# A change to a kernel

A Trainium2 kernel in raw Bass. Each change is traced through the code before it is run; then its result is given, and at the end why.

## The inputs

From the reference program:

~~~python
D_MODEL = 1024
BATCH = 1
SEQ = 512
DEPTH = 1
NSA_HEADS = 8
NSA_KV_GROUPS = 2
NSA_GROUP = NSA_HEADS // NSA_KV_GROUPS
NSA_HEAD_DIM = 64
ROPE_DIM = NSA_HEAD_DIM // 4
ROPE_THETA = 500000.0
CMP_BLOCK = 32
CMP_STRIDE = 16
CMP_HIDDEN = 256
SLC_BLOCK = 64
SLC_TOPK = 16
WINDOW = 512
Q_BLOCK = 128
RET_HEADS = 4
RET_QK_DIM = 128
RET_V_DIM = 256
RET_CHUNK = 128
RET_ROPE_THETA = 10000.0
D_FF = 2816
CONV_WIDTH = 3
EPS = 1e-6
NEG = -1e30
NSA_Q_W = NSA_HEADS * NSA_HEAD_DIM
NSA_KV_W = NSA_KV_GROUPS * NSA_HEAD_DIM
RET_QK_W = RET_HEADS * RET_QK_DIM
RET_V_W = RET_HEADS * RET_V_DIM
IN_SPLITS = (NSA_Q_W, 6 * NSA_KV_W, 3 * NSA_HEADS, RET_QK_W, RET_QK_W, RET_V_W, RET_V_W, 2 * D_MODEL)
IN_PROJ_W = sum(IN_SPLITS)
DEPTH_2 = 2
CHUNK = 64
PLE_DIM = 256
MIX_WIDTH = D_MODEL // 2
POOL_WINDOWS = (2, 4, 8, 16)
POOL_GROUPS = len(POOL_WINDOWS)
POOL_GROUP_DIM = MIX_WIDTH // POOL_GROUPS
ATTN_HEADS = 4
ATTN_HEAD_DIM = MIX_WIDTH // (2 * ATTN_HEADS)
N_BRANCHES = 3
def setup_inputs(seed=0):
    out = dict(first_inputs(seed))
    for name, value in second_inputs(seed + 1).items():
        if name != "x":
            out[name + "_2"] = value
    return out
def setup_inputs(seed=0):
    import zlib
    import numpy as np
    out = dict(_drawn_inputs(seed))
    spreads = {}
    factors = {'cmp_pe_k': 200.0,
     'cmp_pe_v': 8.0,
     'ret_gn_w': 6.121,
     'norm_ffn_w': 2.694,
     'ffn_conv_b': 4.808,
     'lam_k1_2': 5.075,
     'norm_ple_g_2': 3.775}
    for name, (base, spread) in spreads.items():
        noise = np.random.default_rng([zlib.crc32(name.encode()), seed]).standard_normal(out[name].shape)
        drawn = base * np.exp(spread * noise) if base else spread * noise
        out[name] = jnp.asarray(drawn.astype(out[name].dtype))
    for name, factor in factors.items():
        out[name] = (out[name] * factor).astype(out[name].dtype)
    return out
~~~

## The kernel

This version passes the check below. Parts that the changes do not touch are left out, as marked.

~~~python
from contextlib import ExitStack, contextmanager
import numpy as np
import concourse.bass as bass
from concourse import mybir
F32 = mybir.dt.float32
F32R = mybir.dt.float32r
ALU = mybir.AluOpType
ACT = mybir.ActivationFunctionType
AX = mybir.AxisListType
P = 128
S = 512
QT = S // P
D = 1024
KD = D // P
NEG = -1e30
EPS = 1e-6
UNIT = 8 * P
BLOCK = 2 * UNIT
LO_PARTS = 4
HEADS, KVG, DH = 8, 2, 64
CMP_BLOCK, CMP_STRIDE, CMP_HIDDEN = 32, 16, 256
NCMP = (S - CMP_BLOCK) // CMP_STRIDE + 1
ROPE_DIM, ROPE_THETA = DH // 4, 500000.0
RH, RDK, RDV, RET_THETA = 4, 128, 256, 10000.0
DFF = 2816
FT = DFF // P
LAYERS = 2
PH = 4
# ... lines 29 to 43 stand in the diff
U_FFN = U_MIX + MIX_UNITS
U_L = U_FFN + sum(2 * c + 8 for c in FFN_CHUNKS)
L_QK, L_MIX, L_MERGE = 4, 12, 28
# ... lines 47 to 52 left out
C1_MIX, C1_FFN, C1_FIN, C1_GN = 0, 8, 16, 24
# ... lines 54 to 62 left out
PAR_N = max(C1_N, C2_N)
K_ID, K_ONE, K_BD, K_CAUSAL, K_CHUNK = 0, 128, 256, 384, 512
# ... lines 65 to 68 left out
SWAP_NSA = [i + 8 if i < 8 else i - 8 if i < 16 else i for i in range(32)]
# ... lines 70 to 75 left out
    def now(self):
        return self.base + self.k
    def due(self, n=1):
        self.k += n
        return self.now()
    def up(self, n=1):
        self.k += n
        return n
# ... lines 84 to 94 left out
def build(nc, stream, xT, tab, decay, rope, par1, par2, pT, out):
    ctx = ExitStack()
    with ctx:
        def sb(name, shape, dt=F32):
            return ctx.enter_context(nc.sbuf_tensor(name, shape, dt))
        def sem(name):
            return ctx.enter_context(nc.semaphore(name))
        bank = [ctx.enter_context(nc.psum_tensor(f"bank{i}", [P, S], F32)) for i in range(2)]
        both = ctx.enter_context(nc.psum_tensor("both", [P, 2 * S], F32))
        bank += [both[:, 0:S], both[:, S:2 * S]]
        bank += [ctx.enter_context(nc.psum_tensor(f"bank{i}", [P, S], F32)) for i in range(4, 8)]
        scores = both[:, :].rearrange("p (e s) -> p e s", e=2)
        b_s0, b_s1, b_cmp, b_o, b_r0, b_r1 = bank[2:8]
        raw = sb("raw", [P, 2, BLOCK])
        w_hi = sb("w_hi", [P, 2, BLOCK], F32R)
        w_lo = sb("w_lo", [P, 2, BLOCK], F32R)
        a_hi = sb("a_hi", [P, KD, S], F32R)
        a_lo = sb("a_lo", [P, KD, S], F32R)
# ... lines 113 to 116 left out
        par = sb("par", [P, PAR_N])
        cst = sb("cst", [P, K_N])
        rstd = sb("rstd", [P, S])
        ssum = sb("ssum", [P, S])
# ... lines 121 to 123 left out
        tile_c = sb("tile_c", [P, S])[:, :]
        prob = sb("prob", [P, 2, S])
        pt = sb("pt", [P, 2, S])
        small = sb("small", [P, 64])
# ... lines 128 to 130 left out
        ones = cst[:, K_ONE:K_ONE + P]
        ones2 = cst[:, K_BD:K_BD + P]
        tile_a, tile_b, tile_d = ta[:, 16:], tb[:, 16:], td[:, 16:]
        eps = small[:, 60:61]
        decay_t = h[:, 0:4, :]
        rope_cn, rope_sn, rope_cr, rope_sr = (h[:, 4 + i, :] for i in range(4))
        def w1(at, n):
            return work[:, at:at + n]
        k_sw = [w1(g * S, S) for g in range(KVG)]
# ... lines 140 to 145 left out
        vc = w1(at + 32, P)
        gn = w1(at + 160, QT * 24).rearrange("p (i c) -> p i c", c=24)
# ... lines 148 to 150 left out
        hid = w1(at + 256, 128).rearrange("p (k c) -> p k c", c=64)
        hidden_rows = (tile_c, tile_b)
# ... lines 153 to 160 left out
        xc = rp[:, 0:992].rearrange("p (m g c) -> p m g c", g=2, c=NCMP)
# ... lines 162 to 166 left out
        hi_done = sem("unit_hi_done")
        lo_done = sem("unit_lo_done")
        unit_done = sem("unit_done")
        evac = sem("unit_evacuated")
# ... lines 171 to 176 stand in the diff
        gains_landed = sem("gains_landed")
        h_tile_ready = sem("h_tile_ready")
        operand_read = sem("operand_read")
        hi_tile_ready = sem("hi_tile_ready")
        x_square_ready = sem("x_square_ready")
# ... lines 182 to 186 left out
        a_tile_ready = sem("a_tile_ready")
        y_tile_ready = sem("y_tile_ready")
        squares_ready = sem("squares_ready")
        square_sum_done = sem("square_sum_done")
        root_ready = sem("root_ready")
        activated = sem("activated")
        to_activate = sem("to_activate")
        to_transpose = sem("to_transpose")
        transposed = sem("transposed")
        gelu_ready = sem("gelu_ready")
# ... lines 197 to 200 left out
        lower_half_copied = sem("lower_half_copied")
        value_rows_copied = sem("value_rows_copied")
        outputs_copied = sem("outputs_copied")
# ... lines 204 to 209 stand in the diff
        probs_ready = sem("probs_ready")
        probs_transposed = sem("probs_transposed")
        probs_copied = sem("probs_copied")
# ... lines 213 to 218 left out
        vector_step = sem("vector_step")
# ... lines 220 to 223 left out
        def conv_unit_slot(j):
            return (j // 2) % 2, slice((j % 2) * UNIT, (j % 2 + 1) * UNIT)
        @block.sync
        def _(sp):
            sp.dma_start(par[:, 0:C1_FFN], par1[:, 0:C1_FFN]).then_inc(first_gain_landed, 16)
            for k in range(KD):
# ... lines 230 to 235 stand in the diff
                    sp.dma_start(raw[:, s], stream[g * 2 + s]).then_inc(landed[s], 16)
            for s in range(2):
                sp.wait_ge(lo_done, (GROUPS * 4 - 2 + 2 * s) * LO_PARTS)
                sp.dma_start(raw[:, s], stream[s]).then_inc(landed[s], 16)
            for s in range(2):
                sp.wait_ge(landed[s], 16 * (GROUPS + 1))
            for n in range(KD):
                sp.wait_ge(h_tile_ready, KD * (LAYERS - 1) + n + 1)
                sp.dma_start(out[:, n, :], h[:, n, :]).then_inc(out_stored, 16)
# ... lines 245 to 267 stand in the diff
            def scale_output(t):
                pool.wait_ge(output_gated, 4 * t + 4)
                pool.wait_ge(root_inverted, t + 1)
                for e, cols in quarters():
                    pool.tensor_tensor(rg[:, e, cols], rg[:, e, cols], ssum[:, cols], ALU.mult)\
# ... lines 273 to 288 left out
        def _(act):
            def hi_part(u0, j):
                g4 = u0 + (j // 4) * 4
                j %= 4
                s, cols = conv_unit_slot(j)
                if j % 2 == 0:
                    act.wait_ge(landed[s], g4 * 4 + 16)
                act.wait_ge(unit_done, g4 + (j + 1))
                act.activation(w_hi[:, s, cols], raw[:, s, cols], ACT.Copy).then_inc(hi_done, 1)
            def ahead(u0, j):
                hi_part(u0, j + 3)
            pre, res = Count(), Count()
            tables = Count(1)
            sump, root = Count(), Count()
            mx, ex = Count(), Count()
            gelu = Count()
            ptp, ptr, pv = Count(), Count(), Count()
            def load_table(func):
                act.wait_ge(table_loaded, tables.now())
                act.activation(small[:, 54:55], small[:, 55:56], func)\
                    .then_inc(table_loaded, tables.up())
            def tile_root(dst, src, scale, load=True, floor=eps):
                if load:
                    load_table(ACT.Sqrt)
                act.wait_ge(square_sum_done, sump.due())
                act.activation(dst, src, ACT.Sqrt, bias=floor, scale=scale)\
                    .then_inc(root_ready, root.up())
            def square(k, scale=1.0):
                act.activation(m[:, k, :], h[:, k, :], ACT.Square, scale=scale).then_inc(x_square_ready, 1)
            def operand_hi(k, gain):
                act.activation(a_hi[:, k, :], h[:, k, :], ACT.Copy, scale=gain).then_inc(hi_tile_ready, 1)
            act.dma_start(raw[:, 0, 0:UNIT], stream[0, :, 0:UNIT]).then_inc(first_unit_landed, 16)
# ... lines 321 to 365 stand in the diff
                    ins = act.activation(dst, src, ACT.Exp, bias=small[:, b:b + 1], scale=last_scale,
                                         accum_out=small[:, b + 4:b + 5])
                ins.then_inc(exp_ready, ex.up())
            def copy_transposed(parts):
                act.wait_ge(values_added, pv.due())
                act.wait_ge(probs_transposed, ptp.due())
                for dst, src in parts:
                    ins = act.activation(dst, src, ACT.Copy)
                ins.then_inc(probs_copied, ptr.up())
            def lower_half():
                act.wait_ge(values_added, pv.now() + 1)
                act.activation(tile_a[0:DH, :], b_o[DH:P, :], ACT.Copy).then_inc(lower_half_copied, 1)
# ... lines 378 to 382 left out
            def value_rows(e, src):
                act.wait_ge(product_ready, rps.now())
                act.activation(rv[:, :, e * P:(e + 1) * P], src[:, :].rearrange("p (a f) -> p a f", f=P),
                               ACT.Copy).then_inc(value_rows_copied, 1)
# ... lines 387 to 541 left out
        def _(pe):
            pe.sem_inc(unit_done, 4)
            pe.sem_inc(values_added, 1)
            a_rdy, y_rdy = Count(), Count()
            sums, sump = Count(), Count()
            tin, tout = Count(), Count()
            cx, cp = Count(), Count()
# ... lines 549 to 551 left out
            def product(dst, w, rhs_hi, rhs_lo, nk, first=None, start=True, stop=True, ks=None, read=None):
                s, c0 = w
                for k in (range(nk) if ks is None else ks):
                    if first is not None:
                        first(k)
                    cols = slice(c0 + k * P, c0 + (k + 1) * P)
# ... lines 558 to 564 left out
            def unit(u0, j, lag, dsts, rhs, nk, first=None, start=True, stop=True, read=None):
                s, cols = conv_unit_slot(j)
                pe.wait_ge(lo_done, u0 * LO_PARTS + (j + 1) * LO_PARTS)
                pe.wait_ge(evac, u0 + (j + 5 - lag))
                hi, lo = rhs
                for o, dst in enumerate(dsts):
                    ins = product(dst, (s, cols.start + o * nk * P), hi, lo, nk,
                                  first if o == 0 else None, start, stop, read=read)
                ins.then_inc(unit_done, 1)
            def a_op(n=S):
                return (lambda k: a_hi[:, k, :]), (lambda k: a_lo[:, k, :])
            def y_op(at=0):
                return (lambda k: y_hi[:, at + k, :]), (lambda k: y_lo[:, at + k, :])
            def next_a(k):
                pe.wait_ge(a_tile_ready, a_rdy.due())
            def next_y(k):
                pe.wait_ge(y_tile_ready, y_rdy.due())
            def square_sum(dst=None, w=None, src=None):
                pe.wait_ge(squares_ready, sums.due())
                pe.matmul((b_r1 if dst is None else dst)[:, :], ones if w is None else w,
                                  ssum[:, :] if src is None else src, start=True, stop=True)\
                                      .then_inc(square_sum_done, sump.up())
            def transposes(dst, src, n=QT):
# ... lines 588 to 590 left out
                ins.then_inc(transposed, tout.up())
            pe.wait_ge(ones_landed, 16)
            def simple(u0, j, banks=2, first=None, nk=8):
                unit(u0, j, banks, [bank[j % banks][:, :]], a_op(), nk, first)
            def bank4(j):
                return bank[(j + 2) % 4][:, :]
            def result_transposes(u0, j, dst, src):
                pe.wait_ge(evac, u0 + (j + 5))
# ... lines 599 to 629 stand in the diff
                    pe.matmul(dst, x_hi, w_hi[:, s, w], start=q == 0 and k == 0, stop=False)
                    pe.matmul(dst, x_lo, w_hi[:, s, w], start=False, stop=False)
                    ins = pe.matmul(dst, x_hi, w_lo[:, s, w], start=False, stop=q == 3 and k == 3)
                ins.then_inc(unit_done, 1)
# ... lines 634 to 640 stand in the diff
            def compress(kv):
                pe.wait_ge(hidden_ready, kv + 1)
                w2 = par[:, C1_W2 + kv * 128:C1_W2 + (kv + 1) * 128].rearrange("p (k d) -> p k d", d=DH)
                for g in range(KVG):
                    for k in range(2):
                        hc = hid[:, k, g * NCMP:(g + 1) * NCMP]
                        if kv == 0:
                            ins = pe.matmul(b_r0[g * DH:(g + 1) * DH, 0:NCMP], w2[:, k, :], hc,
                                            start=k == 0, stop=k == 1)
                        else:
# ... lines 651 to 667 stand in the diff
                pe.wait_ge(query_turned, KVG * (t + 1))
                def ret_scores(a, dst):
                    pe.matmul(dst[:, 0:S - a * P], rk[:, a * P:(a + 1) * P], rq[:, a * P:S],
                                     start=True, stop=True).then_inc(product_ready, rps.up())
                def ret_transposes(dst, src):
# ... lines 673 to 684 left out
                def attention_scores(j):
                    g, i = j // QT, j % QT
                    n = (i + 1) * P
                    rows = slice(g * DH, (g + 1) * DH)
                    cols = slice(i * P, (i + 1) * P)
# ... lines 690 to 695 left out
                def attention_transposes(j):
                    pe.wait_ge(probs_ready, prb.due())
                    for a in range(j % QT + 1):
                        pe.transpose(b_s0[:, a * P:(a + 1) * P], prob[:, 0, a * P:(a + 1) * P], ident)
                        pe.transpose(b_s1[:, a * P:(a + 1) * P], prob[:, 1, a * P:(a + 1) * P], ident)
                    pe.transpose(b_cmp[0:NCMP, 0:P], pc[:, 0:NCMP], ident)\
# ... lines 702 to 707 stand in the diff
                    pe.matmul(b_o[0:DH, col], vc[:, g * DH:(g + 1) * DH], ptc, start=True, stop=False,
                              skip_group_check=True)
                    for a in range(i + 1):
                        for half in range(2):
                            rows = slice(half * DH, (half + 1) * DH)
                            ins = pe.matmul(b_o[rows, col], v_sw[g][:, a, rows], pt[:, half, a * P:(a + 1) * P],
                                            start=half == 1 and a == 0, stop=a == i, skip_group_check=True)
                    ins.then_inc(values_added, pv.up())
                def retention_products(j):
# ... lines 717 to 730 left out
                    if j == 5:
                        pe.wait_ge(product_read, rfree.due())
                        pe.wait_ge(value_rows_copied, 2 * t + 2)
                        ret_values(0, b_r0)
                        ret_values(1, b_r1)
                    if j == 6:
                        pe.wait_ge(outputs_copied, 2 * t + 2)
                        pe.wait_ge(retention_input_ready, rin.due())
# ... lines 739 to 744 stand in the diff
                        attention_transposes(j)
                attention_scores(0)
                for j in range(RET_UNITS):
                    unit(u0, j, 2, [bank[j % 2][:, :]], a_op(), 8, lambda k, j=j: beside(j, k))
                    if j == 7:
                        square_sum()
# ... lines 751 to 758 left out
            def together(u0, ways, late, rhs, nk, first, lags=()):
                hi, lo = rhs
                for part in (range(nk - late), range(nk - late, nk)):
                    for j in range(ways):
                        s, cols = conv_unit_slot(j)
                        if part[0] == 0:
                            pe.wait_ge(lo_done, u0 * LO_PARTS + (j + 1) * LO_PARTS)
                            pe.wait_ge(evac, u0 + (j + 5 - (lags[j] if j < len(lags) else 4)))
                        ins = product(bank4(j), (s, cols.start), hi, lo, nk, first if j == 0 else None,
                                      ks=part)
                        if part[0] > 0:
                            ins.then_inc(unit_done, 1)
# ... lines 771 to 778 left out
            pairs(U_YA, YA_UNITS, y_op(8), 4, lambda k: pe.wait_ge(attention_out_rounded, KVG * (k + 1)))
# ... lines 780 to 785 left out
            singles(U_MIX, MIX_UNITS, ((lambda k: y_hi[:, merged[k], :]), (lambda k: y_lo[:, merged[k], :])),
                    first=next_y, ways=2, late=4)
# ... lines 788 to 892 left out
        def _(dve):
# ... lines 894 to 906 left out
            def bank4(j):
                return bank[(j + 2) % 4][:, :]
            def leave(u0, j, ins):
                ins.then_inc(evac, 1)
                V.wait_ge(evac, u0 + (j + 5))
            def arrive(u0, j):
                V.wait_ge(vector_step, steps.now())
                V.wait_ge(unit_done, u0 + (j + 5))
            def scaled(dst, src, u0, j):
                arrive(u0, j)
                leave(u0, j, V.tensor_tensor(dst, src, rstd[:, :], ALU.mult))
# ... lines 918 to 926 left out
            def operand_tile(k, g_col):
                g = par[:, g_col + k:g_col + k + 1]
                V.tensor_scalar(a_hi[:, k, :], h[:, k, :], g, None, ALU.mult)\
                    .then_inc(vector_step, steps.up())
                V.wait_ge(vector_step, steps.now())
                V.scalar_tensor_tensor(out=a_lo[:, k, :], in0=h[:, k, :], scalar=g,
                                                in1=a_hi[:, k, :], op0=ALU.mult, op1=ALU.subtract)\
                                                    .then_inc(a_tile_ready, a_rdy.up())
                V.wait_ge(a_tile_ready, a_rdy.now())
            def square_tile(k, last, tmp=tile_a):
# ... lines 937 to 939 left out
                if k:
                    ins = V.tensor_tensor(ssum[:, :], ssum[:, :], tmp, ALU.add)
                    if last:
                        ins.then_inc(squares_ready, sums.up())
                        V.wait_ge(squares_ready, sums.now())
# ... lines 945 to 947 left out
            def rms():
                V.wait_ge(root_ready, root.due())
                V.reciprocal(rstd[:, :], rstd[:, :]).then_inc(vector_step, steps.up())
                V.wait_ge(vector_step, steps.now())
            def rope_in(src, u0, j, swap):
                scaled(tile_a, src, u0, j)
                V.sem_inc(wait_placed, 1)
                V.stream_shuffle(tile_b, tile_a, swap).then_inc(vector_step, steps.up())
            def rope_out(dst, cos, sin):
                V.wait_ge(vector_step, steps.now())
                V.tensor_tensor(tile_b, tile_b, sin, ALU.mult).then_inc(vector_step, steps.up())
                V.tensor_tensor(tile_a, tile_a, cos, ALU.mult).then_inc(vector_step, steps.up())
                V.wait_ge(vector_step, steps.now())
                return V.tensor_tensor(dst, tile_a, tile_b, ALU.add)
            V.memset(small[:, :], 0.0).then_inc(vector_step, steps.up())
# ... lines 963 to 965 left out
            V.memset(vc, 0.0).then_inc(vector_step, steps.up())
            V.memset(ptc, 0.0).then_inc(vector_step, steps.up())
            V.wait_ge(vector_step, steps.now())
# ... lines 969 to 994 stand in the diff
                    .then_inc(vector_step, steps.up())
                V.wait_ge(vector_step, steps.now())
                V.tensor_copy(xc_hi[kv], xc).then_inc(vector_step, steps.up())
                V.wait_ge(vector_step, steps.now())
                V.tensor_tensor(xc_lo[kv], xc, xc_hi[kv], ALU.subtract)\
                    .then_inc(y_tile_ready, y_rdy.up())
                V.wait_ge(y_tile_ready, y_rdy.now())
            def values(j):
# ... lines 1003 to 1044 stand in the diff
                V.wait_ge(scores_ready, score.due())
                diag = scores[:, :, i * P:n]
                V.tensor_tensor(diag, diag, mask.unsqueeze(1).to_broadcast([P, 2, P]), ALU.add)\
                    .then_inc(vector_step, steps.up())
                if cmp:
                    V.tensor_tensor(b_cmp[:, 0:NCMP], b_cmp[:, 0:NCMP],
                                    cst[:, K_CMPA + i * NCMP:K_CMPA + (i + 1) * NCMP], ALU.add)\
# ... lines 1052 to 1095 left out
            def unit_in(t, j):
                u0 = t * RET_UNITS + U_RET
                src = bank[j % 2][:, :]
# ... lines 1099 to 1117 left out
            def attention_out(t, g):
                rows = slice(g * DH, (g + 1) * DH)
# ... lines 1120 to 1131 left out
            def inverse_root(t, quarter):
                if quarter == 0:
                    V.wait_ge(root_ready, root.due())
                cols = slice(quarter * P, (quarter + 1) * P)
# ... lines 1136 to 1143 left out
            def output_lo(t):
                V.wait_ge(output_rounded, 2 * t + 2)
                for e in range(2):
                    V.scalar_tensor_tensor(out=y_lo[:, 2 * t + e, :], in0=rg[:, e, :],
                                           scalar=small[:, 24 + e:25 + e], in1=y_hi[:, 2 * t + e, :],
                                           op0=ALU.mult, op1=ALU.subtract).then_inc(y_tile_ready, y_rdy.up())
                V.wait_ge(y_tile_ready, y_rdy.now())
            def outputs_in(t):
                V.wait_ge(outputs_copied, 2 * t + 2)
                rps.due(2)
                V.tensor_tensor(tile_c, rq, rk, ALU.add).then_inc(retention_input_ready, rin.up())
                V.wait_ge(retention_input_ready, rin.now())
            def slot(t, j):
                last = t - 1 if t > 0 else None
                step_maxima(j)
                if j == 7 and t < RH - 1:
                    next_query(t + 1)
                if j > 0 and j != 6:
# ... lines 1162 to 1168 stand in the diff
                    attention_out(t, 0)
                if last is not None and j == 1:
                    V.wait_ge(output_gated, 4 * last + 4)
                if j == 1:
                    rope_out(rq, rope_cr, rope_sr).then_inc(vector_step, steps.up())
                if j == 2:
                    rope_out(rk, rope_cr, rope_sr).then_inc(retention_input_ready, rin.up())
# ... lines 1176 to 1192 left out
                if j == 7:
# ... lines 1194 to 1201 left out
                    V.tensor_tensor(tile_a, rq, rq, ALU.mult).then_inc(vector_step, steps.up())
                    V.tensor_tensor(ssum[:, :], rk, rk, ALU.mult).then_inc(vector_step, steps.up())
# ... lines 1204 to 1617 left out
def _tables():
# ... lines 1619 to 1624 left out
    half = ROPE_DIM // 2
# ... lines 1626 to 1657 left out
def _unit(w, tiles):
    out = np.zeros((P, 8, P), np.float32)
    for at, (k, n) in enumerate(tiles):
        part = w[k * P:(k + 1) * P, n * P:(n + 1) * P]
        out[:, at, :part.shape[1]] = part
    return out.reshape(P, UNIT)
def _full(w, n, k0=0, nk=8):
    return _unit(w, [(k0 + k, n) for k in range(nk)])
def _cols(w, tiles):
    return np.asarray(w).reshape(tiles, P).T
def _stream(x):
    units = []
    w = x["w_in"][0]
    at = np.cumsum([0, 512, 768, 24, 512, 512, 1024, 1024, 2048])
    q_nsa, kv, g_nsa, q_ret, k_ret, v_ret, g_ret, g_m = (w[:, a:b] for a, b in zip(at[:-1], at[1:]))
    heads = q_nsa.reshape(D, HEADS, DH)
    q_nsa = np.concatenate([heads[:, [t, HEADS // 2 + t]].reshape(D, P) for t in range(4)], axis=1)
    perm = np.concatenate([np.r_[16 * j:16 * j + 16, 64 + 16 * j:80 + 16 * j] for j in range(4)])
    perm = np.concatenate([hd * RDK + perm for hd in range(RH)])
# ... lines 1677 to 1686 stand in the diff
    def two(w, j, nk):
        return _unit(w, [(k, 2 * j + o) for o in range(2) for k in range(nk)])
    rows = x["w_nsa_branch"][0].reshape(HEADS, DH, D)
    w_nsa = np.concatenate([rows[[t, HEADS // 2 + t]].reshape(P, D) for t in range(4)])
    units += [two(w_nsa, j, 4) for j in range(4)]
# ... lines 1692 to 1694 left out
    up, down, t0 = x["w_ffn_up"][0], x["w_ffn_down"][0], 0
# ... lines 1696 to 1734 left out
    for kv, (pe, w2) in enumerate((("cmp_pe_k", "cmp_w2_k"), ("cmp_pe_v", "cmp_w2_v"))):
# ... lines 1736 to 1774 left out
~~~

## The check

Each version is built for the chip and then run in the instruction-level simulator with its race detector on. The run must end, and the outputs must be finite and agree with the reference within bounds. A version can fail by a data race, a semaphore race, a deadlock, NaN or inf, wrong values, a read of memory that it has not written, or a refusal by the build. The simulator fills memory that was never written with NaN and refuses most reads of bytes that still belong to an earlier tile.

## Change 1, to the kernel above

~~~diff
--- before.py
+++ after.py
@@ -29,15 +29,16 @@
 POOL_WINDOWS = (2, 4, 8, 16)
 DFF2 = 4096
 PLE = 256
-NSA_UNITS = 12
-CMP_UNITS = 8
+NSA_UNITS = 20
 RET_UNITS = 8
 YA_UNITS = 4
 YB_UNITS = 16
 MIX_UNITS = 8
 FFN_CHUNKS = (8, 8, 6)
-U_CMP = NSA_UNITS
-U_RET = U_CMP + CMP_UNITS
+NSA_BANK = {u: n for n, u in enumerate((0, 1, 2, 3, 4, 6, 8, 10, 12, 14, 16))}
+U_GATES, U_QUERY = 10, (8, 12, 14, 16)
+U_HIDDEN = (5, 7, 9, 11), (13, 15, 17, 18)
+U_RET = NSA_UNITS
 U_YA = U_RET + RH * RET_UNITS
 U_YB = U_YA + YA_UNITS
 U_MIX = U_YB + YB_UNITS
@@ -171,6 +172,10 @@
         x_tile_landed = [sem(f"x_tile_landed_{k}") for k in range(KD)]
         x_landed = sem("x_landed")
         ones_landed = sem("ones_landed")
+        first_lo_done = sem("first_lo_done")
+        first_hi_ready = sem("first_hi_ready")
+        compress_input_copied = sem("compress_input_copied")
+        hidden_copied = sem("hidden_copied")
         first_gain_landed = sem("first_gain_landed")
         constants_landed = sem("constants_landed")
         tables_landed = sem("tables_landed")
@@ -204,6 +209,7 @@
         query_turned = sem("query_turned")
         hidden_ready = sem("hidden_ready")
         compressed = sem("compressed")
+        compressed_values_ready = sem("compressed_values_ready")
         scores_ready = sem("scores_ready")
         max_ready = sem("max_ready")
         exp_ready = sem("exp_ready")
@@ -230,6 +236,7 @@
                 sp.dma_start(h[:, k, :], xT[:, k, :]).then_inc(x_tile_landed[k], 16)
             sp.dma_start(raw[:, 0, UNIT:], stream[0, :, UNIT:]).then_inc(landed[0], 16)
             sp.dma_start(raw[:, 1], stream[1]).then_inc(landed[1], 16)
+            sp.wait_ge(first_lo_done, 1)
             with sp.Fori(1, GROUPS) as g:
                 for s in range(2):
                     sp.wait_ge(lo_done, g * (4 * LO_PARTS) + (2 * s - 2) * LO_PARTS)
@@ -245,23 +252,24 @@
             sp.wait_ge(out_stored, 16 * KD)
         @block.gpsimd
         def _(pool):
-            def lo_part(u, j):
+            def lo_part(u, j, width=UNIT // LO_PARTS):
                 s, cols = conv_unit_slot(j)
                 pool.wait_ge(hi_done, u + 1)
                 for q in range(LO_PARTS):
-                    part = slice(cols.start + q * UNIT // LO_PARTS, cols.start + (q + 1) * UNIT // LO_PARTS)
+                    part = slice(cols.start + q * UNIT // LO_PARTS, cols.start + q * UNIT // LO_PARTS + width)
                     pool.tensor_tensor(w_lo[:, s, part], raw[:, s, part], w_hi[:, s, part],
                                        ALU.subtract).then_inc(lo_done, 1)
-            with pool.Fori(0, U_RET // 4) as g:
-                for j in range(4):
-                    lo_part(g * 4 + j, j)
+            pool.sem_inc(lo_done, LO_PARTS)
+            for u in range(1, U_RET - 1):
+                lo_part(u, u % 4)
+            lo_part(U_RET - 1, 3, 32)
             for j in range(3):
                 lo_part(U_RET + j, j)
             def quarters():
                 return [(e, slice(c * S // 2, (c + 1) * S // 2)) for e in range(2) for c in range(2)]
             def gate_output(t):
                 pool.wait_ge(activated, t + 2)
-                pool.wait_ge(squares_ready, t + 1)
+                pool.wait_ge(squares_ready, t + 2)
                 for e, cols in quarters():
                     pool.tensor_tensor(rg[:, e, cols], rg[:, e, cols], (rq, rk)[e][:, cols], ALU.mult)\
                         .then_inc(output_gated, 1)
@@ -321,45 +329,67 @@
             act.dma_start(cst[:, K_ONE:K_BD], tab[:, K_ONE:K_BD]).then_inc(ones_landed, 16)
             act.wait_ge(first_unit_landed, 16)
             act.activation(w_hi[:, 0, 0:UNIT], raw[:, 0, 0:UNIT], ACT.Copy).then_inc(hi_done, 1)
+            act.wait_ge(first_gain_landed, 16)
             for k in range(KD):
                 act.wait_ge(x_tile_landed[k], 16)
-                square(k)
+                act.activation(a_hi[:, k, :], h[:, k, :], ACT.Copy, scale=par[:, C1_MIX + k:C1_MIX + k + 1])\
+                    .then_inc(first_hi_ready, 1)
             act.wait_ge(landed[0], 16)
             hi_part(0, 1)
+            for k in range(KD):
+                if k == KD // 2:
+                    hi_part(0, 2)
+                square(k)
             act.dma_start(par[:, C1_FFN:C1_N], par1[:, C1_FFN:C1_N]).then_inc(parameters_landed, 16)
             act.dma_start(cst[:, 0:K_ONE], tab[:, 0:K_ONE]).then_inc(constants_landed, 16)
             act.dma_start(cst[:, K_BD:], tab[:, K_BD:]).then_inc(constants_landed, 16)
             for i in range(LAYERS):
                 act.dma_start(mix_gain[:, i * KD:(i + 1) * KD], par2[i, :, C2_MIX:C2_MIX + KD])\
                     .then_inc(gains_landed, 16)
-            hi_part(0, 2)
+            ahead(0, 0)
             act.wait_ge(to_activate, pre.due())
             act.sem_inc(table_loaded, 1)
+            load_table(ACT.Sqrt)
             act.wait_ge(x_used, 1)
             act.dma_start(h[:, 0:4, :], decay).then_inc(tables_landed, 16)
             act.dma_start(h[:, 4:8, :], rope).then_inc(tables_landed, 16)
-            tile_root(rstd[:, :], b_r1[:, :], 1.0 / D)
+            tile_root(rstd[:, :], b_r1[:, :], 1.0 / D, load=False)
             def run(u0, n):
                 for j in range(n):
                     ahead(u0, j)
-            run(0, NSA_UNITS)
-            act.wait_ge(to_activate, pre.due())
-            act.activation(gn, gn, ACT.Sigmoid).then_inc(activated, res.up())
-            for j in range(CMP_UNITS):
-                if j in (4, 7):
-                    load_table(ACT.Gelu_apprx_tanh)
-                    kv = j // 6
-                    act.wait_ge(evac, U_CMP + kv * 4 + 8)
-                    act.activation(hidden_rows[kv][0:KVG * NCMP, 0:CMP_HIDDEN],
-                                   hidden_rows[kv][0:KVG * NCMP, 0:CMP_HIDDEN], ACT.Gelu_apprx_tanh)\
-                        .then_inc(gelu_ready, gelu.up())
-                ahead(U_CMP, j)
-            load_table(ACT.Exp)
+            def compress_input(kv):
+                act.wait_ge(evac, kv + 5)
+                if kv:
+                    act.wait_ge(y_tile_ready, 1)
+                t16 = (tile_c, tile_d)[kv].rearrange("p (c r) -> p c r", r=CMP_STRIDE)
+                for g in range(KVG):
+                    for par_ in range(2):
+                        for half in range(2):
+                            src = t16[g * DH:(g + 1) * DH, half:half + NCMP, par_::2]
+                            act.activation(xc[par_ * DH:(par_ + 1) * DH, 8 * half:8 * half + 8, g, :],
+                                           src.rearrange("p c r -> p r c"), ACT.Copy)\
+                                .then_inc(compress_input_copied, 1)
+            def hidden_gelu(kv):
+                load_table(ACT.Gelu_apprx_tanh)
+                act.wait_ge(hidden_copied, kv + 1)
+                rows = hidden_rows[kv][0:KVG * NCMP, 0:CMP_HIDDEN]
+                act.activation(rows, rows, ACT.Gelu_apprx_tanh).then_inc(gelu_ready, gelu.up())
             def turn_query(t):
                 for g in range(KVG):
                     act.activation(q_turned[g * DH:(g + 1) * DH, :], m[(1 - g) * DH:(2 - g) * DH, t + 3, :],
                                    ACT.Copy).then_inc(query_turned, 1)
-            turn_query(0)
+            for j in range(1, NSA_UNITS):
+                ahead(0, j)
+                if j in (1, 3):
+                    compress_input(j // 2)
+                if j == 12:
+                    hidden_gelu(0)
+                if j == 14:
+                    act.wait_ge(to_activate, pre.due())
+                    act.activation(gn, gn, ACT.Sigmoid).then_inc(activated, res.up())
+                    turn_query(0)
+            hidden_gelu(1)
+            load_table(ACT.Exp)
             def softmax_step(parts, last_scale):
                 act.wait_ge(max_ready, mx.due())
                 for n, (dst, src, b) in enumerate(parts):
@@ -599,31 +629,35 @@
                 for i in range(QT):
                     ins = pe.transpose(dst[:, i * P:(i + 1) * P], src[:, i * P:(i + 1) * P], ident)
                 ins.then_inc(transposed, tout.up())
-            def x_tile(k):
-                if k > 0:
-                    pe.wait_ge(x_square_ready, k)
-                    pe.matmul(b_r1[:, :], ones, m[:, k - 1, :], start=k == 1, stop=False,
-                              skip_group_check=True)
-                next_a(k)
-            for j in range(NSA_UNITS):
-                unit(0, j, 4, [bank4(j)], a_op(), 8 if j < 11 else 1, x_tile if j == 0 else None)
+            def first_unit(j, first=None, between=None):
+                s, cols = conv_unit_slot(j)
+                pe.wait_ge(hi_done, j + 1)
+                pe.wait_ge(evac, j + 1)
+                for k in range(KD):
+                    if first is not None:
+                        first(k)
+                    w = w_hi[:, s, cols.start + k * P:cols.start + (k + 1) * P]
+                    pe.matmul(bank4(j), w, a_hi[:, k, :], start=k == 0, stop=False)
+                    pe.matmul(bank4(j), w, a_lo[:, k, :], start=False, stop=False)
+                if between is not None:
+                    between()
                 if j == 0:
-                    pe.wait_ge(x_square_ready, KD)
-                    pe.matmul(b_r1[:, :], ones, m[:, KD - 1, :], start=False, stop=True,
-                              skip_group_check=True).then_inc(square_sum_done, sump.up())
-                if j == 3:
-                    pe.wait_ge(constants_landed, 32)
-                    result_transposes(0, 2, b_r0, prob[:, 0, :])
-                if j == 4:
-                    result_transposes(0, 3, b_cmp, prob[:, 1, :])
-            result_transposes(0, 10, b_r0, prob[:, 0, :])
+                    pe.wait_ge(first_lo_done, 1)
+                else:
+                    pe.wait_ge(lo_done, (j + 1) * LO_PARTS)
+                for k in range(KD):
+                    w = w_lo[:, s, cols.start + k * P:cols.start + (k + 1) * P]
+                    ins = pe.matmul(bank4(j), w, a_hi[:, k, :], start=False, stop=k == KD - 1)
+                ins.then_inc(unit_done, 1)
+            for j in range(4):
+                first_unit(j, next_a if j == 0 else None, square_sum if j == 2 else None)
             def hidden_unit(kv, q):
-                j = kv * 4 + q
-                s, cols = conv_unit_slot(j)
-                pe.wait_ge(lo_done, (U_CMP + j + 1) * LO_PARTS)
+                u = U_HIDDEN[kv][q]
+                s, cols = conv_unit_slot(u % 4)
+                pe.wait_ge(lo_done, (u + 1) * LO_PARTS)
                 if q == 0:
-                    pe.wait_ge(evac, U_CMP + 3 + kv)
-                dst = bank[kv][0:KVG * NCMP, 0:CMP_HIDDEN]
+                    pe.wait_ge(y_tile_ready, y_rdy.due())
+                dst = (b_o, b_r1)[kv][0:KVG * NCMP, 0:CMP_HIDDEN]
                 for k in range(4):
                     w = slice(cols.start + k * CMP_HIDDEN, cols.start + (k + 1) * CMP_HIDDEN)
                     x_hi, x_lo = (x[kv][:, 4 * q + k].rearrange("p g c -> p (g c)") for x in (xc_hi, xc_lo))
@@ -634,7 +668,7 @@
             def hidden_transposes(kv):
                 pe.wait_ge(gelu_ready, cx.due())
                 for k in range(2):
-                    ins = pe.transpose(b_cmp[:, k * 64:k * 64 + KVG * NCMP],
+                    ins = pe.transpose((b_cmp, b_r0)[kv][:, k * 64:k * 64 + KVG * NCMP],
                                        hidden_rows[kv][0:KVG * NCMP, k * P:(k + 1) * P],
                                        ident[0:KVG * NCMP, 0:KVG * NCMP])
                 ins.then_inc(transposed, tout.up())
@@ -651,17 +685,28 @@
                             ins = pe.matmul(b_r1[0:NCMP, g * DH:(g + 1) * DH], hc, w2[:, k, :],
                                             start=k == 0, stop=k == 1)
                 ins.then_inc(compressed, cp.up())
-            pe.wait_ge(y_tile_ready, y_rdy.due())
-            for q in range(4):
-                hidden_unit(0, q)
-            pe.wait_ge(y_tile_ready, y_rdy.due())
-            for q in range(4):
-                hidden_unit(1, q)
-                if q == 1:
+            for u in range(4, NSA_UNITS - 1):
+                if u in NSA_BANK:
+                    n = NSA_BANK[u]
+                    unit(u - u % 4, u % 4, u - list(NSA_BANK)[n - 4], [bank4(n)], a_op(), 8)
+                else:
+                    kv = 0 if u in U_HIDDEN[0] else 1
+                    hidden_unit(kv, U_HIDDEN[kv].index(u))
+                if u == 4:
+                    pe.wait_ge(constants_landed, 32)
+                    result_transposes(0, 2, b_r0, prob[:, 0, :])
+                    result_transposes(0, 3, b_cmp, prob[:, 1, :])
+                if u == 12:
+                    result_transposes(0, U_GATES, b_r0, prob[:, 0, :])
+                if u == 14:
                     hidden_transposes(0)
-            compress(0)
-            hidden_transposes(1)
-            compress(1)
+                if u == 16:
+                    compress(0)
+            pe.wait_ge(hi_done, NSA_UNITS)
+            pe.wait_ge(lo_done, NSA_UNITS * LO_PARTS)
+            s, cols = conv_unit_slot(NSA_UNITS - 1)
+            pe.matmul(b_cmp[:, 64:128], w_hi[:, s, cols.start:cols.start + P], a_hi[:, 0, 0:64],
+                      start=True, stop=True).then_inc(unit_done, 1)
             for t in range(RH):
                 u0 = t * RET_UNITS + U_RET
                 pe.wait_ge(to_transpose, tin.due())
@@ -702,6 +747,8 @@
                         .then_inc(probs_transposed, ptp.up())
                 def attention_values(j):
                     g, i = j // QT, j % QT
+                    if (t, j) == (0, 0):
+                        pe.wait_ge(compressed_values_ready, 1)
                     if i == 0:
                         pe.wait_ge(attention_out_read, ofree.due())
                     col = slice(i * P, (i + 1) * P)
@@ -739,6 +786,8 @@
                         pe.matmul(b_r0[:, :], ones, tile_c, start=True, stop=True)\
                             .then_inc(product_ready, rps.up())
                 def beside(j, k):
+                    if (t, j) == (0, 0) and k in (2, 5):
+                        (hidden_transposes if k == 2 else compress)(1)
                     if k == 3 and j > 2:
                         retention_products(j - 1)
                     if k == (5 if j % QT > 1 else 6):
@@ -969,26 +1018,31 @@
             V.memset(eps_squared, EPS * EPS).then_inc(vector_step, steps.up())
             V.memset(eps, EPS).then_inc(to_activate, pre.up())
             V.wait_ge(to_activate, pre.now())
+            V.wait_ge(hi_done, 1)
+            V.tensor_tensor(w_lo[:, 0, 0:UNIT], raw[:, 0, 0:UNIT], w_hi[:, 0, 0:UNIT], ALU.subtract)\
+                .then_inc(first_lo_done, 1)
             V.wait_ge(first_gain_landed, 16)
             for k in range(KD):
-                V.wait_ge(x_tile_landed[k], 16)
-                operand_tile(k, C1_MIX)
-            V.wait_ge(x_square_ready, KD)
+                V.wait_ge(first_hi_ready, k + 1)
+                V.scalar_tensor_tensor(out=a_lo[:, k, :], in0=h[:, k, :], scalar=par[:, C1_MIX + k:C1_MIX + k + 1],
+                                       in1=a_hi[:, k, :], op0=ALU.mult, op1=ALU.subtract)\
+                    .then_inc(a_tile_ready, a_rdy.up())
+            for k in range(1, KD):
+                V.wait_ge(x_square_ready, k + 1)
+                if k > 1:
+                    V.wait_ge(vector_step, steps.now())
+                ins = V.tensor_tensor(ssum[:, :], m[:, 0, :] if k == 1 else ssum[:, :], m[:, k, :], ALU.add)
+                if k < KD - 1:
+                    ins.then_inc(vector_step, steps.up())
+            ins.then_inc(squares_ready, sums.up())
+            V.wait_ge(squares_ready, sums.now())
+            V.wait_ge(a_tile_ready, a_rdy.now())
             V.tensor_copy(small[:, 20:21], h[:, 0, 0:1]).then_inc(x_used, 1)
             rms()
             V.wait_ge(constants_landed, 32)
             V.wait_ge(parameters_landed, 16)
-            for kv in range(2):
-                scaled(tile_a, bank4(kv), 0, kv)
-                t16 = tile_a.rearrange("p (c r) -> p c r", r=CMP_STRIDE)
-                for g in range(KVG):
-                    for par_ in range(2):
-                        for half in range(2):
-                            src = t16[g * DH:(g + 1) * DH, half:half + NCMP, par_::2]
-                            V.tensor_copy(xc[par_ * DH:(par_ + 1) * DH, 8 * half:8 * half + 8, g, :],
-                                               src.rearrange("p c r -> p r c"))\
-                                                   .then_inc(vector_step, steps.up())
-                V.wait_ge(vector_step, steps.now())
+            def compress_operand(kv):
+                V.wait_ge(compress_input_copied, 8 * kv + 8)
                 pe_ = par[:, C1_PE + 16 * kv:C1_PE + 16 * kv + 16]
                 xf = xc.rearrange("p m g c -> p m (g c)")
                 V.tensor_tensor(xf, xf, pe_.unsqueeze(2).to_broadcast([P, 16, 2 * NCMP]), ALU.add)\
@@ -1003,42 +1057,54 @@
                 V.wait_ge(transposed, tout.due())
                 V.tensor_copy(v_sw[j - 2], (b_r0, b_cmp)[j - 2][:, :].rearrange("p (a f) -> p a f", f=P))\
                     .then_inc(vector_step, steps.up())
-            for j in (2, 3):
-                scaled(prob[:, j - 2, :], bank4(j), 0, j)
+            def passed(u):
+                V.sem_inc(evac, 1)
+                V.wait_ge(evac, u + 5)
+            def hidden_in(kv):
+                arrive(0, U_HIDDEN[kv][3])
+                V.tensor_copy(hidden_rows[kv][0:KVG * NCMP, 0:CMP_HIDDEN],
+                              (b_o, b_r1)[kv][0:KVG * NCMP, 0:CMP_HIDDEN]).then_inc(hidden_copied, 1)
+                V.wait_ge(hidden_copied, kv + 1)
+            def hidden_out(kv):
+                V.wait_ge(transposed, tout.due())
+                V.tensor_copy(hid[:, :, 0:KVG * NCMP],
+                              (b_cmp, b_r0)[kv][:, 0:128].rearrange("p (k c) -> p k c", c=64)[:, :, 0:KVG * NCMP])\
+                    .then_inc(hidden_ready, 1)
+                V.wait_ge(hidden_ready, kv + 1)
+            for j, dst in enumerate((tile_c, tile_d, prob[:, 0, :], prob[:, 1, :])):
+                scaled(dst, bank4(j), 0, j)
+            compress_operand(0)
+            V.wait_ge(tables_landed, 32)
+            def rope_unit(u, dst):
+                rope_in(bank4(NSA_BANK[u]), 0, u, SWAP_NSA)
+                rope_out(dst, rope_cn, rope_sn).then_inc(vector_step, steps.up())
+            rope_unit(4, k_sw[0])
+            passed(5)
             values(2)
-            V.wait_ge(tables_landed, 32)
-            for j in range(4, 10):
-                dst = k_sw[j - 4] if j < 6 else m[:, 3 + j - 6, :]
-                rope_in(bank4(j), 0, j, SWAP_NSA)
-                rope_out(dst, rope_cn, rope_sn).then_inc(vector_step, steps.up())
-                if j == 4:
-                    values(3)
-            scaled(prob[:, 0, :], bank4(10), 0, 10)
-            arrive(0, 11)
-            leave(0, 11, V.tensor_copy(small[:, 21:22], bank4(11)[:, 0:1]))
+            values(3)
+            compress_operand(1)
+            rope_unit(6, k_sw[1])
+            passed(7)
+            rope_unit(U_QUERY[0], m[:, 3, :])
+            passed(9)
+            scaled(prob[:, 0, :], bank4(NSA_BANK[U_GATES]), 0, U_GATES)
+            passed(11)
+            hidden_in(0)
+            rope_unit(U_QUERY[1], m[:, 4, :])
+            passed(13)
             V.wait_ge(transposed, tout.due())
             V.tensor_copy(gn, b_r0[:, :].rearrange("p (i c) -> p i c", c=P)[:, :, 0:24])\
                 .then_inc(to_activate, pre.up())
             V.wait_ge(to_activate, pre.now())
-            def hidden_in(kv):
-                arrive(U_CMP, kv * 4 + 3)
-                V.tensor_copy(hidden_rows[kv][0:KVG * NCMP, 0:CMP_HIDDEN],
-                              bank[kv][0:KVG * NCMP, 0:CMP_HIDDEN]).then_inc(evac, 4)
-                V.wait_ge(evac, U_CMP + kv * 4 + 8)
-            def hidden_out(kv):
-                V.wait_ge(transposed, tout.due())
-                V.tensor_copy(hid[:, :, 0:KVG * NCMP],
-                              b_cmp[:, 0:128].rearrange("p (k c) -> p k c", c=64)[:, :, 0:KVG * NCMP])\
-                    .then_inc(hidden_ready, 1)
-                V.wait_ge(hidden_ready, kv + 1)
-            hidden_in(0)
+            rope_unit(U_QUERY[2], m[:, 5, :])
+            passed(15)
             hidden_out(0)
-            hidden_in(1)
+            rope_unit(U_QUERY[3], m[:, 6, :])
             V.wait_ge(compressed, cp.due())
             V.tensor_copy(kc[:, 0:NCMP], b_r0[:, 0:NCMP]).then_inc(vector_step, steps.up())
-            hidden_out(1)
-            V.wait_ge(compressed, cp.due())
-            V.tensor_copy(vc[0:NCMP, :], b_r1[0:NCMP, 0:P]).then_inc(vector_step, steps.up())
+            for u in (17, 18, 19):
+                passed(u)
+            hidden_in(1)
             V.wait_ge(activated, res.due())
             def maxima(i, mask, scale, cmp=0):
                 n = (i + 1) * P
@@ -1162,7 +1228,12 @@
                     unit_in(t, j - 1)
                 elif j == 0 and last is not None:
                     unit_in(last, 7)
+                if (t, j) == (0, 0):
+                    hidden_out(1)
                 step_probs(t, j)
+                if (t, j) == (0, 0):
+                    V.wait_ge(compressed, cp.due())
+                    V.tensor_copy(vc[0:NCMP, :], b_r1[0:NCMP, 0:P]).then_inc(compressed_values_ready, 1)
                 if last is not None and j == 0:
                     attention_out(last, 1)
                 if j == 4:
@@ -1677,10 +1748,13 @@
     q_ret, k_ret = q_ret[:, perm], k_ret[:, perm]
     groups = [np.concatenate([kv[:, s * P + g * DH:s * P + (g + 1) * DH] for s in pair], axis=1)
               for pair in ((3, 5), (2, 4)) for g in range(KVG)]
-    units += [_full(kv, n) for n in (0, 1)] + [_full(w, 0) for w in groups]
-    units += [_full(q_nsa, n) for n in range(4)] + [_full(g_nsa, 0), np.zeros((P, UNIT), np.float32)]
-    for w1 in (x["cmp_w1_k"][0], x["cmp_w1_v"][0]):
-        units += [_unit(w1, [(4 * q + k, n) for k in range(4) for n in range(2)]) for q in range(4)]
+    hidden = [_unit(w1, [(4 * q + k, n) for k in range(4) for n in range(2)])
+              for w1 in (x["cmp_w1_k"][0], x["cmp_w1_v"][0]) for q in range(4)]
+    units += [_full(kv, 0), _full(kv, 1), _full(groups[0], 0), _full(groups[1], 0)]
+    units += [_full(groups[2], 0), hidden[0], _full(groups[3], 0), hidden[1]]
+    units += [_full(q_nsa, 0), hidden[2], _full(g_nsa, 0), hidden[3]]
+    units += [_full(q_nsa, 1), hidden[4], _full(q_nsa, 2), hidden[5]]
+    units += [_full(q_nsa, 3), hidden[6], hidden[7], np.zeros((P, UNIT), np.float32)]
     for hd in range(RH):
         units += [_full(q_ret, hd), _full(k_ret, hd), _full(v_ret, 2 * hd), _full(v_ret, 2 * hd + 1)]
         units += [_full(g_m, 2 * hd), _full(g_ret, 2 * hd), _full(g_ret, 2 * hd + 1), _full(g_m, 2 * hd + 1)]
~~~

### Trace

1. Hunks in order.
- Constants: `NSA_UNITS = 20`, `NSA_BANK`, `U_HIDDEN`; `U_RET` stays 20.
- Semaphores: `first_lo_done`, `first_hi_ready`, `compress_input_copied`, `hidden_copied`, `compressed_values_ready`.
- SP: one wait before the `raw` refill loop.
- Pool: `lo_done` gets 4 up front, units 1 to 18 full, unit 19 only 32 columns per part; `gate_output` waits `t + 2`.
- ACT: writes first `a_hi`, squares later, fills `xc` from `tile_c`/`tile_d`, gelu and gates at j = 12, 14, 19.
- PE: `first_unit`, `square_sum` at j = 2, hidden units interleaved into `b_o`/`b_r1`, tiny unit 19 into `b_cmp`, second compression moved into retention unit 0.
- DVE: first `w_lo`, `a_lo`, sum of squares, new evacuation order, `passed`, late `vc`.
- `_stream`: units reordered.

2. Stream against consumers. Units 0..19 are kv0, kv1, groups 0, 1, 2, h0, group 3, h1, q0, h2, gates, h3, q1, h4, q2, h5, q3, h6, h7, zeros. `U_HIDDEN` is (5,7,9,11),(13,15,17,18); `U_QUERY` is 8,12,14,16; `U_GATES` is 10. `k_sw` comes from 4 and 6, `m[:, 3..6]` from the queries. All agree.

3. Weight slots. `hi_part` for unit u waits `unit_done >= u + 1`; with the initial 4 that means unit u-4 is finished. ACT issues 0, 1, 2, then `ahead(0, 0)` = 3, then j = 1..19 gives 4..22, so the retention phase still starts at 23. Unit 4 overwrites unit 0's columns only after PE finished unit 0, which had waited `first_lo_done`. Pool writes unit 4's `w_lo` after `hi_done` 5, hence after DVE's write too.

4. Does the early `pool.sem_inc(lo_done, LO_PARTS)` release `raw` too soon? SP at g = 1, s = 0 waits 8: the free 4 plus unit 1's four. DVE's read of unit 0 is covered by `sp.wait_ge(first_lo_done, 1)`. PE at j = 0 uses `first_lo_done`, at j = 1 waits 8. At g = 1, s = 1 the wait is 16, units 0 to 3. Closed.

5. Unit 19. `w_lo` is partly stale, but PE reads only `w_hi[:, s, cols.start:cols.start + P]`, written under `hi_done` 20. Its output, `b_cmp[:, 64:128]`, was last read by `hidden_out(0)`, which PE passed through `hidden_ready` in `compress(0)`. The four Pool increments take `lo_done` to 80, so later absolute counts hold.

6. First operands. ACT waits `first_gain_landed` and each `x_tile_landed[k]`, writes `a_hi`, increments `first_hi_ready`; DVE waits k+1 and writes `a_lo`; PE waits `a_tile_ready`. `h` is refilled after `x_used`: DVE has waited `squares_ready` (all eight ACT squares done) and `a_tile_ready` 8. The DVE sum chain waits `vector_step` from k = 2 on, so the same-engine read-after-write that the Trainium skill's VectorE page calls unsafe has its semaphore.

7. Does PE stall at j = 2 on `squares_ready`? It needs ACT squares, preceded by `hi_part(0, 1)` and `hi_part(0, 2)`, which need `unit_done` 2 and 3, both met by the initial 4. ACT's unit 3 needs 4, also met. No cycle. `square_sum` writes `b_r1`, another bank than the open group, as `ret_scores` also does mid-unit. V and PE each count `sums` once more; Pool's `t + 2` matches.

8. Banks. `unit` waits `evac >= u + 5 - lag` = `list(NSA_BANK)[n-4] + 5`. Unit 4 (n 4): 5, unit 0 left. Unit 6: 6. Unit 12 (n 8): 9, unit 4 left. Unit 16 (n 10): 13, unit 8 left. DVE raises `evac` in unit order with `passed` for 5, 7, 9, 11, 13, 15, 17, 18, 19, ending at 24. Early `passed` increments free no bank, since hidden units do not use the rotating ones. Unit 20 in `bank[0]` waits 23; unit 16, its last user, left at 21. `b_s0` and `b_s1` last held units 12 and 14, left before `hidden_out(0)`, which PE awaited.

9. `xc`. ACT's first fill waits `evac` 5 (`tile_c` written), the second 6 plus `y_tile_ready` 1, which DVE raises on completion of `xc_lo[0]`, the last read of `xc`. Slices: `half:half + 31` of 32, `par_::2` gives 8, destination 8 by 31. DVE waits 8 then 16. ACT at j = 1 needs unit 0 done, at j = 3 units 1 and 2; PE units 0 to 3 need neither fill. Closed. Whether `xc_hi` shares bytes with anything newly live lies in left-out lines.

10. Hidden group 0: `b_o`, units 5 to 11, `start` once and `stop` once with other banks between. Group 1: `b_r1`, whose square sum ACT read before `rms`, before `compress_operand(1)` and `y_tile_ready` 2. `hidden_in(0)` overwrites `tile_c` after DVE saw `compress_input_copied` 8.

11. Transposes. PE order: values 2, values 3, gates (u = 12), hidden 0 (u = 14), hidden 1. DVE consumes in that order. Gates wait `evac` 15, raised by unit 10's scaling; by then `values(2)` has read `b_r0`. `prob[:, 0, :]` is rewritten only after that transpose was awaited. At u = 14 PE waits gelu 1: ACT j = 12 needs unit 11 done and `hidden_copied` 1, both earlier. ACT j = 14 needs unit 13 and the gate copy, both reachable. `compress(0)` into `b_r0` follows the `gn` copy through `hidden_ready`.

12. `turn_query(0)` at j = 14 reads `m[:, 3, :]`, made by unit 8; DVE waited `vector_step` in later `arrive` calls before `to_activate`. The home of `q_turned` is left out, and hidden units 15, 17, 18 still read `xc_hi[1]`; no printed line shows a shared byte.

13. Late compression. PE retention unit 0: `attention_scores(0)`, k = 2 `hidden_transposes(1)` into `b_r0`, k = 5 `compress(1)`, k = 6 attention transposes. DVE: `step_maxima(0)`, `hidden_out(1)`, `step_probs`, `vc` copy. PE k = 2 needs gelu 2, which needs `hidden_in(1)`, before any slot. PE k = 5 needs `hidden_ready` 2, which needs the maxima, whose scores are already issued. PE k = 6 needs probabilities, which precede the `compressed` wait. No cycle. `b_r0` holds keys copied to `kc` before `hidden_in(1)`, whose `arrive` waits `vector_step`. `hid` is rewritten after DVE waited `compressed` 1. `b_cmp` holds live scores, and the transpose avoids it.

14. Is `vc` read before it is written? `attention_values(0)` at (0, 0) waits `compressed_values_ready`, raised on completion of the copy. `tile_b` holds hidden rows until `hidden_out(1)`; printed rope writes to `tile_b` end with unit 16 and resume in later slots. Lines 1052 to 1095 are left out.

15. Tables. `load_table(ACT.Sqrt)` follows `sem_inc(table_loaded, 1)` and the `to_activate` wait, so `small` is written; `tile_root(..., load=False)` keeps one count.

16. Weighing. No printed line shows a fault. The riskiest new access is PE's `vc` and `b_r0`/`b_r1` traffic inside retention unit 0, closed by `pe.wait_ge(compressed_values_ready, 1)` and `hidden_ready`. The remaining doubt is buffer sharing in left-out lines (`q_turned`, `xc_hi`). The forecast is a pass.

Verdict before the run: it passes the check (chance of passing: 80 in 100).

### Result

The version passed the check. It also gave the right result on a Trainium2 chip.

## Why change 1 passed

A near version failed with a semaphore race:

~~~text
SemaphoreRace: Pool (I-208) increments semaphore 104:unit_lo_done from 76 to 80 and is not ordered after PE (I-2861)'s wait for it >= 68, which can be met by Pool (I-193) (incremented it to 65), Pool (I-194) (incremented it to 66), Pool (I-195) (incremented it to 67), Pool (I-196) (incremented it to 68) and also by this update: on hardware the wait may pass after either.
~~~

From that version to this one:

~~~diff
--- before.py
+++ after.py
@@ -210,4 +210,5 @@
         hidden_ready = sem("hidden_ready")
         compressed = sem("compressed")
+        compressed_values_ready = sem("compressed_values_ready")
         scores_ready = sem("scores_ready")
         max_ready = sem("max_ready")
@@ -252,9 +253,9 @@
         @block.gpsimd
         def _(pool):
-            def lo_part(u, j):
+            def lo_part(u, j, width=UNIT // LO_PARTS):
                 s, cols = conv_unit_slot(j)
                 pool.wait_ge(hi_done, u + 1)
                 for q in range(LO_PARTS):
-                    part = slice(cols.start + q * UNIT // LO_PARTS, cols.start + (q + 1) * UNIT // LO_PARTS)
+                    part = slice(cols.start + q * UNIT // LO_PARTS, cols.start + q * UNIT // LO_PARTS + width)
                     pool.tensor_tensor(w_lo[:, s, part], raw[:, s, part], w_hi[:, s, part],
                                        ALU.subtract).then_inc(lo_done, 1)
@@ -262,6 +263,5 @@
             for u in range(1, U_RET - 1):
                 lo_part(u, u % 4)
-            pool.wait_ge(hi_done, U_RET)
-            pool.sem_inc(lo_done, LO_PARTS)
+            lo_part(U_RET - 1, 3, 32)
             for j in range(3):
                 lo_part(U_RET + j, j)
@@ -748,4 +748,6 @@
                 def attention_values(j):
                     g, i = j // QT, j % QT
+                    if (t, j) == (0, 0):
+                        pe.wait_ge(compressed_values_ready, 1)
                     if i == 0:
                         pe.wait_ge(attention_out_read, ofree.due())
@@ -1232,5 +1234,5 @@
                 if (t, j) == (0, 0):
                     V.wait_ge(compressed, cp.due())
-                    V.tensor_copy(vc[0:NCMP, :], b_r1[0:NCMP, 0:P]).then_inc(vector_step, steps.up())
+                    V.tensor_copy(vc[0:NCMP, :], b_r1[0:NCMP, 0:P]).then_inc(compressed_values_ready, 1)
                 if last is not None and j == 0:
                     attention_out(last, 1)
~~~

The easiest place to break is the `lo_done` count for unit 19, whose low part PE never reads. The near version ended Pool's run with `pool.wait_ge(hi_done, U_RET)` and `pool.sem_inc(lo_done, LO_PARTS)`. Its message says the step from 76 to 80 is not ordered after PE's wait for 68, which I-193 to I-196 (65 to 68, the four parts of unit 16) are meant to meet.

The added wait orders too little. ACT's twentieth `hi_done` needs `unit_done` 20, so PE has finished unit 15 and passed its wait for 64. The waits for 68, 72 and 76 may still be open. A bare `sem_inc` tracks no earlier `tensor_tensor`; the Trainium skill's PSUM page says a sequencer-only increment waits for dispatch, not completion. Four early counts could therefore stand in for unfinished low parts.

`lo_part(U_RET - 1, 3, 32)` attaches the four increments to real Pool subtractions behind unit 18's. The total stays 4 + 18·4 + 4 = 80. The remaining bare `pool.sem_inc(lo_done, LO_PARTS)` is safe because it precedes all Pool subtractions.

The late `vc` copy now has its own edge, `compressed_values_ready`, which PE awaits. The message does not name that pair, so whether the near version also raced there is not shown.

The trace in hindsight. Steps 4 and 5 carry the outcome: the early four counts are recounted correctly, and unit 19's four bring `lo_done` to 80. Step 5 checks only the total; it does not ask whether the increments ride on engine instructions or come from the sequencer, which is the difference between the two versions that the message concerns. Step 14 closes the `vc` read correctly. Steps 9, 12 and 14 left buffer sharing or rope writes in left-out lines open; the pass found no fault in them on the runs made. Step 16 named `vc` as the riskiest access and passed over `lo_done`.

To carry over. When a dummy unit's completion counts are kept up on a semaphore that earlier compute instructions also raise, check that the increments are ordered after the ones those instructions make, for example by being attached to engine instructions behind them, or that every earlier wait is already past; a wait on another engine's progress may cover only some of those waits.
